# A change to a kernel

A Trainium2 kernel in Tile. Each change is traced through the code before it is run; then its result is given, and at the end why.

## The inputs

From the reference program:

~~~python
D_MODEL = 1024
BATCH = 1
SEQ = 128
DEPTH = 1
DEC_BATCH = 1
DEC_SEQ = 1024
PAST_LEN = 128
GRID_W = 64
HEAD_DIM = 64
N_HEADS_A = 8
N_KV_A = 2
N_HEADS_B = 8
N_KV_B = 2
WIDTH_A = N_HEADS_A * HEAD_DIM
WIDTH_B = N_HEADS_B * HEAD_DIM
MIX_WIDTH = WIDTH_A + WIDTH_B
KV_W_A = N_KV_A * HEAD_DIM
KV_W_B = N_KV_B * HEAD_DIM
SPLIT_SIZES = (WIDTH_A, KV_W_A, KV_W_A, WIDTH_A, WIDTH_B, KV_W_B, KV_W_B, WIDTH_B)
SPLIT_IDX = tuple(int(v) for v in np.cumsum(SPLIT_SIZES)[:-1])
IN_WIDTH = int(sum(SPLIT_SIZES))
Q_BLOCK = 128
WINDOW = 128
ROPE_THETA = 10000.0
EPS = 1e-6
NEG_INF = -1e30
kernel_name = "hybrid_parallel_gqa_window_diffusion_step"
_drawn_inputs = setup_inputs
def setup_inputs(seed: int = 0) -> dict:
    key = jax.random.key(seed)
    ks = jax.random.split(key, 20)
    f32 = jnp.float32
    nrm = lambda k, shape, s: jax.random.normal(k, shape, f32) * s
    return {
        "x_prompt": nrm(ks[0], (BATCH, SEQ, D_MODEL), 1.0),
        "x_sample": nrm(ks[1], (DEC_BATCH, DEC_SEQ, D_MODEL), 1.0),
        "cache_k_a": nrm(ks[2], (DEC_BATCH, DEPTH, PAST_LEN, N_KV_A, HEAD_DIM), 1.0),
        "cache_v_a": nrm(ks[3], (DEC_BATCH, DEPTH, PAST_LEN, N_KV_A, HEAD_DIM), 1.0),
        "cache_k_b": nrm(ks[4], (DEC_BATCH, DEPTH, PAST_LEN, N_KV_B, HEAD_DIM), 1.0),
        "cache_v_b": nrm(ks[5], (DEC_BATCH, DEPTH, PAST_LEN, N_KV_B, HEAD_DIM), 1.0),
        "c": nrm(ks[6], (DEC_BATCH, D_MODEL), 1.0),
        "c_ctx": nrm(ks[7], (D_MODEL,), 1.0),
        "w_mod": nrm(ks[8], (DEPTH, D_MODEL, 3 * D_MODEL), 0.02),
        "b_mod": nrm(ks[9], (DEPTH, 3 * D_MODEL), 0.02),
        "norm_gain": 1.0 + nrm(ks[10], (DEPTH, D_MODEL), 0.02),
        "w_in": nrm(ks[11], (DEPTH, D_MODEL, IN_WIDTH), D_MODEL ** -0.5),
        "qn_a": 1.0 + nrm(ks[12], (DEPTH, HEAD_DIM), 0.02),
        "kn_a": 1.0 + nrm(ks[13], (DEPTH, HEAD_DIM), 0.02),
        "qn_b": 1.0 + nrm(ks[14], (DEPTH, HEAD_DIM), 0.02),
        "kn_b": 1.0 + nrm(ks[15], (DEPTH, HEAD_DIM), 0.02),
        "sink_b": nrm(ks[16], (DEPTH, N_HEADS_B), 0.5),
        "w_out": nrm(ks[17], (DEPTH, MIX_WIDTH, D_MODEL), MIX_WIDTH ** -0.5),
    }
def setup_inputs(seed=0):
    import zlib
    import numpy as np
    out = dict(_drawn_inputs(seed))
    spreads = {}
    factors = {'cache_k_a': 8.0,
     'cache_v_a': 8.0,
     'cache_k_b': 7.668,
     'cache_v_b': 6.31,
     'norm_gain': 3.059,
     'qn_a': 8.0,
     'kn_a': 2.791,
     'qn_b': 8.0,
     'kn_b': 3.039,
     'sink_b': 8.0}
    for name, (base, spread) in spreads.items():
        noise = np.random.default_rng([zlib.crc32(name.encode()), seed]).standard_normal(out[name].shape)
        drawn = base * np.exp(spread * noise) if base else spread * noise
        out[name] = __import__('jax').numpy.asarray(drawn.astype(out[name].dtype))
    for name, factor in factors.items():
        out[name] = (out[name] * factor).astype(out[name].dtype)
    return out
~~~

## The kernel

This version passes the check below. Parts that the changes do not touch are left out, as marked.

~~~python
from contextlib import ExitStack
import numpy as np
import concourse.bass as bass
import concourse.tile as tile
from concourse import mybir
from concourse._compat import with_exitstack
F32 = mybir.dt.float32
F32R = mybir.dt.float32r
BF16 = mybir.dt.bfloat16
AF = mybir.ActivationFunctionType
ALU = mybir.AluOpType
AX = mybir.AxisListType
PSUM = bass.MemoryType.PSUM
DRAM = bass.MemoryType.DRAM
P = 128
D = 1024
KT = D // P
HD = 64
NT = 9
TOK = NT * P
NL = 8
GRID_W = 64
THETA = 10000.0
EPS = 1e-6
NEG = -1e30
CQ = {0: 0, 1: 1280}
CG = {0: 768, 1: 2048}
CKV = {0: 512, 1: 1792}
WRAW = 3
PROMPT_AT = 32
KS = (0, 1, 4, 5, 2, 3, 6, 7)
PL_DVE = (4,)
LAG = 3
LEAD = 4
EARLY = (0, 2)
LOADED = 4
NAT_AT = (0, 1, 2, 3)
NAT_FIRST = (0, 1, 2, 3)
MX_AT = (-4, -3, -2, -2, -1, 4, 5, 5, 7, 7, 8, 8)
MX_FIRST = (0, 1, 2, 2, 3, 4, 4, 5, 6, 6, 7, 8)
PH_DVE = 0
MX_END = 10
SPLIT_LAG = 2
WO_LATE = {12: 10, 13: 11, 11: 21, 14: 22, 15: 23}
LATE_RATE = 4
LATE_AT = (6, 7, 8, 9)
WO_STEPS = ((0, 4, 4), (1, 5, 5), (2, 6), (3, 7), (4, 8, 6), (5, 9), (6, 11), (7, 12, 10), (8, 13), (9, 14), (10, 16))
TURN = 2
PUT_LOW = 2
QUERY_AT = (0, 2, 3, 6)
PAD = 2
SECOND_FROM = 5
WARM = (8, 4)
LOADLEAD = 5
OUTRATE = 2.5
PADRATE = 3
POOL_LO = ("gb",)
NOG = 5
PES = 3
GATE_LATE = 2
END_AT = (1, 4, 6, 9)
PROMPT_END = (2, 4, 5, 7)
QTS = 5
PROMPT_LEAD = 4
EX_AT = (2, 2, 5)
ROWS_AT = (1, 1, 4, 6)
KV_ORDER = [0] + list(range(1, NT))
GATE_AT = (3, 7)
QUERY_LAST = (0, 1, 2, 4)
CACHE_AT = 8
VC_AT = 6
ONES_AT = 14
KEY_AT = (1, 3, 4)
KEY_TURN = 3
KEYS = 3
AHEAD = 3
THIRDS = [(0, 512), (512, 768), (768, TOK)]
GROUP = (1, 2, 4)
def place(t):
    return (t - 1) % NT
def in_order(tc, engines=None):
    last = {}
    for ins in tc.nc.cur_bb.bb.instructions:
        e = ins.engine
        if engines is not None and e not in engines:
            continue
        if e in last:
            tc.add_manual_dep(ins, last[e].name,
                              mybir.DependencyInfo(mybir.DependencyClass.NoSync, mybir.DependencyReason.DATA),
                              reason="in_order")
        last[e] = ins
@with_exitstack
def hybrid_step(ctx, tc, x_prompt, x_sample, cache_k_a, cache_v_a, cache_k_b, cache_v_b,
                cols, w_mod_ss, w_mod_g, b_mod, w_in, qn_a, kn_a, qn_b, kn_b, sink_b, w_out,
                k_ident, k_cos, k_sin, k_mask,
                y_prompt, y_sample, new_k_a, new_v_a, new_k_b, new_v_b):
    nc = tc.nc
    x_tile = [x_prompt[0]] + [x_sample[0, P * i : P * i + P, :] for i in range(NL)]
    y_tile = [y_prompt[0]] + [y_sample[0, P * i : P * i + P, :] for i in range(NL)]
    w_in, w_out = w_in[0], w_out[0]
    dram = ctx.enter_context(tc.tile_pool(name="dram", bufs=1, space=DRAM))
    q_dram = [[dram.tile([P, 1024], F32, name=f"qd{t}_{m}") for m in range(2)] for t in range(NT)]
    g_dram = dram.tile([16 * HD, TOK], F32, name="gd")
    gate_row = dram.tile([2, D], F32, name="gate_row")
    r_dram = [dram.tile([4, P], F32, name=f"rd{i}") for i in range(2 * NL)]
    agenda = {}
    now = [0]
    def later(n, f):
        agenda.setdefault(now[0] + n, []).append(f)
    def tick():
        now[0] += 1
        for f in agenda.pop(now[0], ()):
            f()
    ps = ctx.enter_context(tc.tile_pool(name="ps", bufs=1, space=PSUM))
    BANKS = {"A": 2, "B": 2, "C": 2, "D": 1, "E": 1}
    turn = {"mm": 0, "tr": 0}
    mm_tags = ["BAAB"]
    def bank(tag, name):
        return ps.tile([P, 512], F32, tag=tag, name=name, bufs=BANKS[tag])
    def bank_mm(name):
        turn["mm"] += 1
        return bank(mm_tags[0][turn["mm"] % len(mm_tags[0])], name)
    def bank_tr(name):
        turn["tr"] += 1
        return bank("DE"[turn["tr"] % 2], name)
    cst = ctx.enter_context(tc.tile_pool(name="cst", bufs=1))
    ident_r = cst.tile([P, P], F32R, name="ident_r")
    ident_b = cst.tile([P, P], BF16, name="ident_b")
    few = ctx.enter_context(tc.tile_pool(name="few", bufs=1, side="right"))
    sink = few.tile([P, 8], F32, name="sink")
    nsink = few.tile([P, 8], F32, name="nsink")
    mhalf = few.tile([P, 8], F32, name="mhalf")
    nc.vector.memset(mhalf, -0.5)
    m_nat = [few.tile([P, 4], F32R, name=f"m_nat{i}") for i in range(2)]
    diag = few.tile([4, 4], F32, name="diag")
    few.tile([P, 8], F32, name="pad0")
    def rsqrt_mean(pool, ss, n, width, name):
        ms = pool.tile([P, width], F32, tag="ms", name=f"ms_{name}")
        nc.vector.tensor_scalar(ms, ss, 1.0 / n, EPS, op0=ALU.mult, op1=ALU.add)
        r = pool.tile([P, width], F32, tag="rs", name=f"rs_{name}")
        nc.gpsimd.tensor_tensor(r, ms, mhalf[:, :width], op=ALU.pow)
        return r
    p1 = ExitStack()
    hp = ctx.enter_context(tc.tile_pool(name="hT", bufs=1))
    h_tile = {}
    for i, (a, b) in enumerate(THIRDS):
        for lo in range(2):
            for c in range(0, KT, GROUP[i]):
                h_tile[lo, i, c] = hp.tile([P, GROUP[i], b - a], F32R, tag=f"h{lo}{i}{c}", name=f"h{lo}_{i}_{c}")
    def h_at(lo, i, k, to):
        c = k - k % GROUP[i]
        return h_tile[lo, i, c][:, k - c, to]
    def third(ts):
        for i, (a, b) in enumerate(THIRDS):
            if a <= ts.start and ts.stop <= b:
                return i, slice(ts.start - a, ts.stop - a)
    sm = p1.enter_context(tc.tile_pool(name="sm", bufs=1))
    gain4 = sm.tile([P, 4, HD], F32, name="gain4")
    gsw4 = sm.tile([P, 4, HD], F32, name="gsw4")
    a_mod = sm.tile([P, KT, 2], F32, name="a_mod")
    b_col = sm.tile([P, KT, 2], F32, name="b_col")
    silc = sm.tile([P, 16], F32, name="silc")
    sm.tile([P, 16], F32, name="pad1")
    wrp = p1.enter_context(tc.tile_pool(name="wr", bufs=WRAW))
    wp = p1.enter_context(tc.tile_pool(name="w", bufs=8))
    class Weights:
        def __init__(self, cols, tag):
            self.pools = [(wrp, WRAW)] * KT
            self.cols, self.tag, self.hi, self.lo, self.raw = cols, tag, [], [], []
        def load(self):
            k = len(self.raw)
            if k == KT:
                return
            pool, bufs = self.pools[k]
            raw = pool.tile([P, 512], F32, tag="raw", name=f"raw{self.tag}_{k}", bufs=bufs)
            o = 0
            for c0, n in self.cols:
                nc.sync.dma_start(raw[:, o : o + n], w_in[P * k : P * k + P, c0 : c0 + n])
                o += n
            self.raw.append(raw)
        def load_all(self):
            for _ in range(sum(n for _, n in set(self.pools))):
                self.load()
        def split(self, eng=None):
            k = len(self.hi)
            h = wp.tile([P, 512], F32R, tag="whi", name=f"whi{self.tag}_{k}")
            l = wp.tile([P, 512], F32R, tag="wlo", name=f"wlo{self.tag}_{k}")
            nc.scalar.copy(h, self.raw[k])
            eng = eng or (nc.gpsimd if self.tag in POOL_LO and k % 2 else nc.vector)
            eng.tensor_tensor(l, self.raw[k], h, op=ALU.subtract)
            self.hi.append(h)
            self.lo.append(l)
            self.load()
    W_QA = Weights([(CQ[0], 512)], "qa")
    W_QB = Weights([(CQ[1], 512)], "qb")
    W_GA = Weights([(CG[0], 512)], "ga")
    W_KV = Weights([(CKV[0], 256), (CKV[1], 256)], "kv")
    W_GB = Weights([(CG[1], 512)], "gb")
    def project(out, w, t, k):
        i, tok = third(slice(P * place(t), P * place(t) + P))
        nc.tensor.matmul(out, h_at(0, i, k, tok), w.hi[k], start=(k == 0), stop=False)
        nc.tensor.matmul(out, h_at(0, i, k, tok), w.lo[k], start=False, stop=False)
        nc.tensor.matmul(out, h_at(1, i, k, tok), w.hi[k], start=False, stop=(k == KT - 1))
    def gate_products(out, w, ch, ts, k, first=True, last=True, part=None):
        cs = slice(P * ch, P * ch + P)
        if part != 1:
            gate_high(out, w, cs, ts, k, first)
        if part != 0:
            i, to = third(ts)
            nc.tensor.matmul(out, w.hi[k][:, cs], h_at(1, i, k, to), start=False, stop=(k == KT - 1 and last))
    def gate_high(out, w, cs, ts, k, first):
        i, to = third(ts)
        nc.tensor.matmul(out, w.hi[k][:, cs], h_at(0, i, k, to), start=(k == 0 and first), stop=False)
        nc.tensor.matmul(out, w.lo[k][:, cs], h_at(0, i, k, to), start=False, stop=False)
    beside = [0.0, 0.0, []]
    def block(out, mm, nxt, end):
        for half in range(2):
            tick()
            for k in range(4 * half, 4 * half + 4):
                mm(k)
                if end and k >= SPLIT_LAG:
                    nxt.split()
                beside[0] += beside[1]
                while beside[0] >= 1.0 and beside[2]:
                    beside[0] -= 1.0
                    beside[2].pop(0)()
        if end:
            for k in range(SPLIT_LAG):
                nxt.split()
    sg_tile = []
    def put_gates(pg, m, ch, ts):
        n = ts.stop - ts.start
        sg = sg_tile[-1](f"sg{m}_{ch}_{ts.start}")[:, 0:n]
        nc.scalar.activation(sg, pg, AF.Silu)
        r0 = 512 * m + P * ch
        (nc.scalar, nc.sync)[m].dma_start(g_dram[r0 : r0 + P, ts], sg)
    def put_pair(pg, ch):
        sg = sg_tile[-1](f"sgp{ch}")
        nc.scalar.activation(sg, pg, AF.Silu)
        nc.scalar.dma_start(g_dram[P * ch : P * ch + 2 * P, 512:768].rearrange("(c p) n -> p c n", p=P),
                            sg.rearrange("p (c n) -> p c n", c=2))
    def gates(w, m, nxt, thirds):
        pieces = [(ch, slice(a, b)) for a, b in thirds for ch in range(4)]
        for ch, ts in pieces:
            pg = bank_mm(f"pg{m}_{ch}_{ts.start}")[:, 0 : ts.stop - ts.start]
            block(pg, lambda k: gate_products(pg, w, ch, ts, k), nxt, nxt and (ch, ts) == pieces[-1])
            later(1, lambda pg=pg, ch=ch, ts=ts: put_gates(pg, m, ch, ts))
            yield
    FIRST = [1, 2, 3, 4, 5, 6]
    with tc.tile_pool(name="st", bufs=2, side="right") as st:
        ident = st.tile([P, P], F32, name="ident", bufs=1)
# ... lines 252 to 255 left out
        colt = st.tile([P, 48], F32, name="colt", bufs=1)
        nc.sync.dma_start(colt, cols)
        st.tile([P, 16], F32, name="pad3", bufs=1)
        wm = []
        def load_wm(j):
            w = st.tile([P, KT, 2, P], F32, tag="wm", name=f"wm{j}", bufs=3)
            for ks in (slice(0, 4), slice(4, 8)) if j == 0 else (slice(0, 8),):
                nc.sync.dma_start(w[:, ks], w_mod_ss[j][:, ks])
            wm.append(w)
        nc.scalar.activation(silc, colt[:, 0:16], AF.Silu)
        bsc1 = st.tile([P, 8], F32, name="bsc1", bufs=1)
        st.tile([P, 24], F32, name="pad4", bufs=1)
        nc.vector.tensor_scalar(bsc1, colt[:, 32:40], 1.0, None, op0=ALU.add)
        sil2 = silc.rearrange("p (c k) -> p k c", c=2)
        sil32 = st.tile([P, KT, 32], F32, name="sil32", bufs=1)
# ... lines 271 to 273 left out
        def modulate_rows(j):
            pm = pmod[j] = bank_tr(f"pm{j}")
            for k in range(KT):
                a = 32 * (k % 4)
                nc.tensor.matmul(pm[a : a + 32, 0:256], sil32[:, k, :], wm[j][:, k].rearrange("p s n -> p (s n)"),
                                 start=(k < 4), stop=(k >= 4), tile_position=(0, a))
            mrows[j] = st.tile([P, 256], F32, tag="mrows", name=f"mrows{j}")
            (nc.scalar.copy if j > 1 else nc.vector.tensor_copy)(mrows[j], pm[:, 0:256])
        def modulate(j):
            pm = pmod.pop(j)[:, 256:512]
            for s in range(2):
                cs = slice(P * s, P * s + P)
                nc.tensor.transpose(pm[:, cs], mrows[j][:, cs], ident)
            m4 = st.tile([P, 2, 2], F32, tag="m4", name=f"m4_{j}")
            nc.vector.tensor_reduce(m4, pm.rearrange("p (s g c) -> p s c g", s=2, c=32)[:, :, 0:2, :], axis=AX.X,
                                    op=ALU.add)
            nc.vector.tensor_scalar(a_mod[:, j, :], m4[:, 0], bsc1[:, j : j + 1], colt[:, 16 + j : 17 + j],
                                    op0=ALU.add, op1=ALU.mult)
            nc.vector.tensor_scalar(b_col[:, j, :], m4[:, 1], colt[:, 24 + j : 25 + j], None, op0=ALU.add)
        xn, rx, px = {}, {}, {}
        xT = st.tile([P, KT, TOK], F32, name="xT", bufs=1)
        def load_x(t):
            xn[t] = st.tile([P, D], F32, tag="xn", name=f"xn{t}", bufs=4)
            nc.sync.dma_start(xn[t], x_tile[t])
        def squares(t):
            sq = st.tile([P, D], BF16, tag="sq", name=f"sq{t}", bufs=1)
            ss = st.tile([P, 1], F32, tag="ss", name=f"ss{t}")
            nc.scalar.activation(sq, xn[t], AF.Square, accum_out=ss)
            ms = st.tile([P, 1], F32, tag="ms", name=f"msx{t}")
            nc.gpsimd.tensor_scalar(ms, ss, 1.0 / D, EPS, op0=ALU.mult, op1=ALU.add)
            rx[t] = st.tile([P, 1], F32, tag="rs", name=f"rsx{t}", bufs=4)
            nc.gpsimd.tensor_tensor(rx[t], ms, mhalf[:, 0:1], op=ALU.pow)
        def scaled(t):
            nc.vector.tensor_scalar(xn[t], xn[t], rx.pop(t), None, op0=ALU.mult)
        def turned_tile(t, tags, between=None):
            for c in range(2):
                if c and between:
                    between()
                px[t, c] = bank(tags[c], f"px{t}_{c}")
                for i in range(4):
                    k = 4 * c + i
                    nc.tensor.transpose(px[t, c][:, P * i : P * i + P], xn[t][:, P * k : P * k + P], ident)
        def keep(t, c, copy):
            at = slice(P * place(t), P * place(t) + P)
            copy(xT[:, 4 * c : 4 * c + 4, at], px.pop((t, c)).rearrange("p (k n) -> p k n", n=P))
        def modulated(j, t0, n, cond):
            w = P * n
            dst = slice(P * place(t0), P * place(t0) + w)
            i, to = third(dst)
            a, b = (x[:, j, cond : cond + 1] for x in (a_mod, b_col))
            hf = st.tile([P, 512], F32, tag="hf", name=f"hf{j}_{t0}", bufs=3)
            nc.scalar.activation(h_at(0, i, j, to), xT[:, j, dst], AF.Identity, scale=a, bias=b)
            nc.vector.tensor_scalar(hf[:, :w], xT[:, j, dst], a, b, op0=ALU.mult, op1=ALU.add)
            nc.gpsimd.tensor_tensor(h_at(1, i, j, to), hf[:, :w], h_at(0, i, j, to), op=ALU.subtract)
# ... lines 328 to 339 left out
        def warm(n):
            idle = bank("D", "idle")
            for _ in range(n):
                nc.tensor.matmul(idle, ident_b, ident_b.unsqueeze(1).to_broadcast([P, 4, P]), start=True, stop=True)
        second = [x for k in range(KT) for x in ((k, 7, 2, 0), (k, 0, 1, 1))]
        def first_gates(ch, k, part=None):
            gate_products(big[ch], W_GA, ch, slice(0, 512), k, part=part)
        def next_gates(ch, k):
            o = 256 * (ch % 2)
            gate_products(small[ch // 2][:, o : o + 256], W_GA, ch, slice(512, 768), k, ch % 2 == 0, ch % 2 == 1)
        def more():
            if second:
                modulated(*second.pop(0))
# ... lines 353 to 374 left out
        warm(WARM[1])
        big = [bank("AABB"[ch], f"pg0_{ch}_f") for ch in range(4)]
        sg_tile.append(lambda n: st.tile([P, 512], F32, tag="sg", name=n))
        rest = {3: 7, 4: 8, 5: 0}
        for j in range(1, KT + 2):
# ... lines 380 to 387 left out
            if j == 2:
                turned_tile(6, "CC")
                for c in range(2):
                    keep(6, c, copies[c])
                small = [bank("C", f"pg0_{ch}_s") for ch in (0, 2)]
                for k in range(2):
                    modulated(k, 5, 2, 0)
# ... lines 395 to 418 left out
            if j == 1:
                turned_tile(5, "DE")
                for c in range(2):
                    keep(5, c, copies[c])
            if j in rest:
                turned_tile(rest[j], "DE")
                for c in range(2):
                    keep(rest[j], c, copies[c])
# ... lines 427 to 433 left out
            if KT - 2 <= j < KT:
                raw = st.tile([P, KT, 2, P], F32, tag="wm", name=f"raw_qa{j}", bufs=3).rearrange(
# ... lines 436 to 446 left out
        for _ in gates(W_GA, 0, W_QA, THIRDS[2:]):
# ... lines 448 to 460 left out
    def rope_products(pool, qn, nh, tab_c, tab_s, t, name, bufs=2):
        cb = tab_c[:, t - 1, :].unsqueeze(1).to_broadcast([P, nh, HD])
        ra = pool.tile([P, nh, HD], F32, tag="ra", name=f"ra_{name}", bufs=bufs)
        nc.vector.tensor_tensor(ra, qn, cb, op=ALU.mult)
        rb = pool.tile([P, nh, HD], F32, tag="rb", name=f"rb_{name}", bufs=bufs)
        rv = rb.rearrange("p h (b s f) -> p h b s f", s=2, f=16)
        qv = qn.rearrange("p h (b s f) -> p h b s f", s=2, f=16)
        sv = tab_s[:, t - 1, :].rearrange("p (b s f) -> p b s f", s=2, f=16)
        for s in range(2):
            nc.vector.tensor_tensor(rv[:, :, :, s, :], qv[:, :, :, 1 - s, :],
                                    sv[:, :, s, :].unsqueeze(1).to_broadcast([P, nh, 2, 16]), op=ALU.mult)
        return ra, rb
    def rope_tables(pool, which, wait):
        out = []
        for n, src, g in (("tcos", k_cos, gain4), ("tsin", k_sin, gsw4)):
            tab = pool.tile([P, NL, HD], F32, name=f"{n}{which}", bufs=1)
            nc.sync.dma_start(tab, src)
            later(wait, lambda tab=tab, g=g: nc.vector.tensor_tensor(
                tab, tab, g[:, which, :].unsqueeze(1).to_broadcast([P, NL, HD]), op=ALU.mult))
            out.append(tab)
        return out
    with tc.tile_pool(name="qt", bufs=2, side="right") as qt:
        for w in (W_QB, W_KV):
            w.pools = [(qt, KT)] * KT
        sil32 = qt.tile([P, KT, 32], F32, name="sil32g", bufs=1)
# ... lines 486 to 488 left out
        def gate_sum(n, pg):
            for a in range(0, P, 32):
                nc.vector.tensor_tensor(bg[n], pg[a : a + 2], bg[n], op=ALU.add)
            nc.sync.dma_start(gate_row[:, 512 * n : 512 * n + 512], bg[n])
        def gate_rows(n):
            pg = bank_mm(f"pgate{n}")
            for k in range(KT):
                a = 32 * (k % 4)
                nc.tensor.matmul(pg[a : a + 32], sil32[:, k, :], wg[2 * n + k // 4][:, k % 4, :],
                                 start=(k < 4), stop=(k >= 4), tile_position=(0, a))
            later(1, lambda: gate_sum(n, pg))
        def load_wg(i):
            n, b = divmod(i, 2)
            wg.append(qt.tile([P, 4, 512], F32, tag="wg", name=f"wg{i}"))
            nc.sync.dma_start(wg[i], w_mod_g[512 * b : 512 * b + 512, 512 * n : 512 * n + 512].rearrange(
                "(k p) n -> p k n", p=P))
        def query(pq, m, t, tabs, n=1):
# ... lines 506 to 508 left out
            def squares():
                sq = qt.tile([P, 8, HD], F32, tag="sq", name=f"sq{nm}")
                nc.scalar.activation(sq, pqv, AF.Square)
                ss = qt.tile([P, 8], F32, tag="ss", name=f"ss{nm}")
                nc.vector.tensor_reduce(ss, sq, axis=AX.X, op=ALU.add)
                v["r"] = rsqrt_mean(qt, ss, HD, 8, nm)
            def scale():
                qn = qt.tile([P, 8, HD], F32, tag="qn", name=f"qn{nm}")
                nc.vector.tensor_tensor(qn, pqv, v["r"].unsqueeze(2).to_broadcast([P, 8, HD]), op=ALU.mult)
                v["qn"] = qn
                if t:
                    v["rot"] = rope_products(qt, qn, 8, *tabs[m], t, nm)
            def rotated():
                qf = qt.tile([P, 4, 2, HD], F32, tag="qf", name=f"qf{nm}", bufs=3)
                out = qf.rearrange("p h g d -> p g h d")
                pair = lambda a: a.rearrange("p (g h) d -> p g h d", g=2)
                if t:
                    nc.vector.tensor_tensor(out, *(pair(a) for a in v["rot"]), op=ALU.add)
                else:
                    nc.vector.tensor_tensor(
                        out, pair(v["qn"]), gain4[:, 2 * m, :].unsqueeze(1).unsqueeze(1).to_broadcast([P, 2, 4, HD]),
                        op=ALU.mult)
                v["qf"] = qf
            def turned():
                ptq = bank_tr(f"pt{nm}")
                for h in range(4):
                    nc.tensor.transpose(ptq[:, P * h : P * h + P], v["qf"][:, h].rearrange("p g d -> p (g d)"),
                                        ident_r.bitcast(F32))
                qo = [qt.tile([P, 512], F32R, tag=f"qo{i}", name=f"qo{i}{nm}") for i in range(2)]
                nc.scalar.copy(qo[0], ptq)
                put(qo[0], 0)
                later(1, lambda: low(ptq, qo))
            def low(ptq, qo):
                nc.vector.tensor_tensor(qo[1], ptq, qo[0], op=ALU.subtract)
                later(PUT_LOW, lambda: put(qo[1], 1))
            def put(part, i):
                for g in range(2):
                    nc.scalar.dma_start(q_dram[t][m][64 * i : 64 * i + 64, 512 * g : 512 * g + 512],
                                       part[64 * g : 64 * g + 64].bitcast(F32))
# ... lines 548 to 550 left out
        for m in range(2):
            w, nxt = ((W_QA, W_QB), (W_QB, W_KV))[m]
            ts = list(range(1, NT)) + [0]
            for t in ts:
# ... lines 555 to 557 left out
                if (m, t) in ((0, ts[-2]), (1, ts[GATE_AT[0]])):
# ... lines 559 to 561 left out
                    if n == 0:
                        bgt = qt.tile([34, 512], F32, name="bg", bufs=1)
# ... lines 564 to 572 left out
        vc = wrp.tile([P, 512], F32, tag="raw", name="vc")[:, 0:256].rearrange("p (m g d) -> p m g d", m=2, g=2)
# ... lines 574 to 583 left out
    kv = ctx.enter_context(tc.tile_pool(name="kv", bufs=1, side="right"))
    kha = kv.tile([P, 2, 9, P], F32R, name="kha")
    kla = kv.tile([68, 2, 9, P], F32R, name="kla")
    khb = kv.tile([P, 2, 12, P], F32R, name="khb")
    klb = kv.tile([P, 2, 12, P], F32R, name="klb")
    khp = kv.tile([P, 4, P], F32R, name="khp")
    klp = kv.tile([P, 4, P], F32R, name="klp")
    v_hi = kv.tile([P, 2, 20, 2, HD], F32R, name="v_hi")
    v_lo = kv.tile([P, 20, HD], F32R, name="v_lo")
    POS = [0, 2, 3, 5, 6, 8, 9, 11]
    def window(t):
        return (0 if t == 1 else POS[t - 2]), (12 if t == NL else POS[t] + 1)
    def split_values(src, j):
        nc.vector.tensor_tensor(v_lo[:, j : j + 2, :], src[:, 0], v_hi[:, 0, j : j + 2, 0, :], op=ALU.subtract)
        nc.vector.tensor_tensor(v_hi[:, 1, j : j + 2, 1, :], src[:, 1], v_hi[:, 1, j : j + 2, 0, :], op=ALU.subtract)
    with tc.tile_pool(name="kt", bufs=2) as kt:
        W_GB.pools[WRAW : WRAW + 2] = [(kt, 2)] * 2
        sg_tile.append(lambda n: kt.tile([P, 512], F32, tag="kh", name=n, bufs=KEYS))
# ... lines 602 to 609 left out
        for n, src in (("kcos", k_cos), ("ksin", k_sin)):
            tabs.append(kt.tile([P, NL, HD], F32, name=n, bufs=1))
            nc.sync.dma_start(tabs[-1], src)
        def two(a):
            return a.unsqueeze(2).to_broadcast([P, 4, 2, HD])
        def put_keys(k2, blk, idx, nm, n):
            def turned():
# ... lines 617 to 624 left out
                else:
# ... lines 626 to 632 left out
                    else:
                        at = POS[blk - 1]
                        nc.scalar.copy(khb[:, :, at, :], p4[:, 2:4])
                        low.append((klb[:, :, at, :], p4[:, 2:4], khb[:, :, at, :]))
                later(1, lambda: [nc.vector.tensor_tensor(*a, op=ALU.subtract) for a in low])
            later(n + KEY_TURN, turned)
        def put_values(src, t):
            j = 2 * t if t else 18
            nc.scalar.copy(v_hi[:, :, j : j + 2, 0, :], src)
            later(1, lambda: split_values(src, j))
        def key(pk, t, idx):
# ... lines 644 to 646 left out
            def squares():
                sq = kt.tile([P, 2, 2, HD], F32, tag="sq", name=f"sq{nm}", bufs=1)
                nc.scalar.activation(sq, pkv[:, :, 0], AF.Square)
                ss = kt.tile([P, 4], F32, tag="ss", name=f"ss{nm}")
                nc.vector.tensor_reduce(ss, sq.rearrange("p m g d -> p (m g) d"), axis=AX.X, op=ALU.add)
                v["r"] = rsqrt_mean(kt, ss, HD, 4, nm)
                put_values(pkv[:, :, 1], t)
                if t == 0:
                    vn = kt.tile([P, 4, HD], F32, name="vn", bufs=1).rearrange("p (m g) d -> p m g d", m=2)
                    nc.scalar.copy(vn, pkv[:, :, 1])
                    for m in range(2):
                        nc.sync.dma_start((new_v_a, new_v_b)[m][0, 0], vn[:, m])
            def scale():
                kn = kt.tile([P, 4, HD], F32, tag="kn", name=f"kn{nm}", bufs=1)
                for m in range(2):
                    for g in range(2):
                        i = 2 * m + g
                        nc.vector.scalar_tensor_tensor(kn[:, i], pkv[:, m, 0, g], v["r"][:, i : i + 1],
                                                       gain4[:, 2 * m + 1, :], op0=ALU.mult, op1=ALU.mult)
                v["kn"] = kn
                if t:
                    v["rot"] = rope_products(kt, kn, 4, *tabs, t, nm, 1)
            def final():
                k2 = kt.tile([P, 4, 2, HD], F32, tag="kh", name=f"k2{nm}", bufs=KEYS)
                if t:
                    nc.vector.tensor_tensor(k2, *(two(a) for a in v["rot"]), op=ALU.add)
                else:
                    nc.vector.tensor_copy(k2, two(v["kn"]))
                    for m in range(2):
                        nc.sync.dma_start((new_k_a, new_k_b)[m][0, 0], k2[:, 2 * m : 2 * m + 2, 0])
                put_keys(k2, t if t else -1, idx, nm, 0)
                tick_now()
            for d, f in zip(KEY_AT, (squares, scale, final)):
                later(d, f)
        def tick_now():
            for f in agenda.pop(now[0], ()):
                f()
        def cached():
            k2 = kt.tile([P, 4, 2, HD], F32, tag="kh", name="k2c", bufs=KEYS)
            nc.scalar.copy(k2, two(kc))
            put_keys(k2, 0, 0, "c", 0)
            tick_now()
# ... lines 689 to 702 left out
        later(1, lambda: sg_tile.append(lambda n: wrp.tile([P, 512], F32, tag="raw", name=n)))
        mm_tags[0] = "BC"
        for _ in range(4):
            next(gb)
    qs = ctx.enter_context(tc.tile_pool(name="qs", bufs=2, side="right"))
    qs.tile([P, 8], F32, name="pad2", bufs=1)
    qp = ctx.enter_context(tc.tile_pool(name="qp", bufs=2, side="right"))
    units = [(t, m, g) for t in range(1, NT) for g in range(2) for m in range(2)]
    units[PROMPT_AT:PROMPT_AT] = [(0, m, g) for g in range(2) for m in range(2)]
    NU = len(units)
# ... lines 713 to 715 left out
    def u_load(i):
        t, m, g = units[i]
        more = i % QTS > 3
        qt_ = (qp2[0] if more else qp).tile([P, 512], F32R, tag="qt", name=f"qt{i}", bufs=QTS - 4 if more else 4)
        nc.sync.dma_start(qt_.bitcast(F32), q_dram[t][m][:, 512 * g : 512 * g + 512])
        qtile[i] = qt_
    def max_items(i):
        t, m, g = units[i]
        out = []
        def item(h, b):
            if h == 0 and b == 0:
                mxtile[i] = qs.tile([P, 4, 3], F32, tag="mx", name=f"mx{i}", bufs=3)
            mx = mxtile[i]
            lhs = qtile[i][:, P * h : P * h + P]
            pm = bank("A", f"pmx{i}_{h}_{b}")
            if t == 0:
                for h in range(4):
                    hs = slice(P * h, P * h + P)
                    nc.tensor.matmul(pm[:, hs], qtile[i][:, hs], khp[:, g, :], start=True, stop=True)
                nc.vector.tensor_reduce(mx[:, :, 0], pm.rearrange("p (h n) -> p h n", h=4), axis=AX.X, op=ALU.max)
            else:
                nc.tensor.matmul(pm[:, 0:384], lhs, kha[:, g, 3 * b : 3 * b + 3, :], start=True, stop=True)
                nc.vector.tensor_reduce(mx[:, h, b : b + 1], pm[:, 0:384], axis=AX.X, op=ALU.max)
        def finish():
            qb_ = qp.tile([68, 512], F32R, tag="qb", name=f"qb{i}", bufs=2)
            nc.sync.dma_start(qb_[0:64, :].bitcast(F32), q_dram[t][m][0:64, 512 * g : 512 * g + 512])
            qbtile[i] = qb_
            mx = mxtile.pop(i)
            mn = m_nat[i // 2 % 2]
            if t > 0:
                m4 = qs.tile([P, 4], F32, tag="m4", name=f"m4{i}", bufs=3)
                nc.vector.tensor_reduce(m4, mx, axis=AX.X, op=ALU.max)
            else:
                m4 = mx[:, :, 0]
            nc.vector.tensor_scalar(mn, m4, -1.0, None, op0=ALU.mult)
            later(TURN, transpose)
        def transpose():
            pt = bank("A", f"ptm{i}")
            nc.tensor.transpose(pt[0:4, 0:P].bitcast(F32R), m_nat[i // 2 % 2], ident_r)
            nc.vector.tensor_tensor(qbtile[i][64:68, :].rearrange("p (h n) -> p h n", h=4),
                                    pt[0:4, 0:P].unsqueeze(1).to_broadcast([4, 4, P]),
                                    diag.unsqueeze(2).to_broadcast([4, 4, P]), op=ALU.mult)
        for h in range(4 if t else 1):
            for b in range(3 if t > 0 else 1):
                out.append(lambda h=h, b=b: item(h, b))
        return out, finish
    def weight_items(i):
        t, m, g = units[i]
        v = {}
        def small(name):
            return qs.tile([P, 4], F32, tag=name, name=f"{name}{i}")
        def first(n):
            if t:
                penat[i] = qp2[0].tile([P, 4, 512], F32, tag="pen", name=f"pen{i}")[:, :, 0:n]
            else:
                penat[i] = w3.tile([P, 512], F32, tag="pe", name=f"pen{i}", bufs=PES).rearrange(
                    "p (h n) -> p h n", h=4)
            for x in ("nm", "sum", "ex", "inv"):
                v[x] = small(x)
        def exp(h, s, scale):
            nc.scalar.activation(penat[i][:, h], s, AF.Exp, bias=v["nm"][:, h : h + 1], scale=scale,
                                 accum_out=v["sum"][:, h : h + 1])
        def item(h):
# ... lines 779 to 782 left out
            lhs = qtile[i][:, P * h : P * h + P]
            s = bank("A", f"sn{i}_{h}")[:, 0:n]
            nc.tensor.matmul(s, lhs, khb[:, g, p0:p1_, :], start=True, stop=False)
            nc.tensor.matmul(s, lhs, klb[:, g, p0:p1_, :], start=False, stop=True)
# ... lines 787 to 790 left out
        def prompt():
            first(P)
            s = bank("A", f"sn{i}")
            for h in range(4):
                hs = slice(P * h, P * h + P)
                nc.tensor.matmul(s[:, hs], qtile[i][:, hs], khp[:, 2 + g, :], start=True, stop=False)
                nc.tensor.matmul(s[:, hs], qtile[i][:, hs], klp[:, 2 + g, :], start=False, stop=True)
            mx = small("mx4")
            nc.vector.tensor_reduce(mx, s.rearrange("p (h n) -> p h n", h=4), axis=AX.X, op=ALU.max)
            nc.vector.scalar_tensor_tensor(v["nm"], mx, -1.0, nsink[:, 4 * g : 4 * g + 4], op0=ALU.mult, op1=ALU.min)
            for h in range(4):
                exp(h, s[:, P * h : P * h + P], 1.0)
        def finish():
            nc.gpsimd.tensor_tensor(v["ex"], v["nm"], sink[:, 4 * g : 4 * g + 4], op=ALU.add)
            if t:
                later(EX_AT[0], sinks)
                later(EX_AT[1], total)
                later(EX_AT[2], divide)
            else:
                sinks()
                later(1, total)
                later(1, divide)
        def sinks():
            nc.scalar.activation(v["ex"], v["ex"], AF.Exp)
        def total():
            nc.gpsimd.tensor_tensor(v["sum"], v["sum"], v["ex"], op=ALU.add)
        def divide():
            nc.vector.reciprocal(v["inv"], v["sum"])
            if t == 0:
                for h in range(4):
                    nc.vector.tensor_scalar(penat[i][:, h], penat[i][:, h], v["inv"][:, h : h + 1], None, op0=ALU.mult)
                return
            later(ROWS_AT[0], turned)
            later(ROWS_AT[1], put)
            later(ROWS_AT[2], rows)
            later(ROWS_AT[3], lambda: nc.gpsimd.tensor_tensor(sgl[i], sgl[i], v["rows"], op=ALU.mult))
        def turned():
            v["pt"] = bank("A", f"pti{i}")[0:4, 0:P]
            nc.tensor.transpose(v["pt"], v["inv"], ident_r.bitcast(F32))
        def put():
            iv = spare[0:4, 512 : 512 + P]
            nc.scalar.copy(iv, v["pt"])
            nc.sync.dma_start(r_dram[i // 2], iv)
        def rows():
            v["rows"] = spare[:, 512:768].rearrange("p (c n) -> p c n", c=2)
            for s in range(2):
                nc.sync.dma_start(v["rows"][HD * s : HD * s + HD],
                                  r_dram[i // 2].rearrange("(c s) n -> s c n", s=2)[s : s + 1].to_broadcast([HD, 2, P]))
        return ([lambda h=h: item(h) for h in range(4)] if t else [prompt]), finish
    wo_raw, wo_parts, wo_big = {}, {}, {}
    STAGE = {0: (1, 0, 7), 1: (0, 0, 7), 2: (1, 0, 6), 3: (0, 0, 6), 4: (1, 0, 7), 5: (0, 0, 7), 6: (1, 0, 7),
             7: (0, 1, 6), 8: (1, 1, 6), 9: (1, 1, 4), 10: (0, 1, 6)}
    def h_slot(lo, i, c, name):
        t = hp.tile([P, GROUP[i], THIRDS[i][1] - THIRDS[i][0]], F32R, tag=f"h{lo}{i}{c}", name=name)
        return t.rearrange("p k n -> p (k n)")
    def load_wo(i, pool=None):
        n, k = divmod(i, KT)
        if i in STAGE:
            wo_raw[i] = h_slot(*STAGE[i], f"wraw{i}").bitcast(F32)
        else:
            wo_raw[i] = pool.tile([P, 512], F32, tag="yt", name=f"wraw{i}")
        nc.sync.dma_start(wo_raw[i], w_out[P * k : P * k + P, 512 * n : 512 * n + 512])
    def wo_place(lo, i):
        if i < 8:
            return h_slot(lo, 0, i, f"wo{lo}_{i}")
        if i < 12:
            return h_slot(lo, 1, 2 * (i - 8), f"wo{lo}_{i}")
        a, o = divmod(4 * lo + i - 12, 3)
        if a not in wo_big:
            wo_big[a] = h_slot(a // 2, 2, 4 * (a % 2), f"wo_big{a}")
        return wo_big[a][:, 512 * o : 512 * o + 512]
    def split_wo(i):
        raw = wo_raw.pop(i)
        hi, lo = (wo_place(j, i) for j in range(2))
        wo_parts[i] = hi, lo
        nc.vector.tensor_copy(hi, raw)
        (nc.gpsimd if i % 2 else nc.vector).tensor_tensor(lo, raw, hi, op=ALU.subtract)
    mask = qp.tile([P, 512], BF16, name="mask", bufs=1)
    mask32 = wrp.tile([P, 512], F32, tag="raw", name="mask32")
# ... lines 870 to 873 left out
    for i in EARLY:
        items, end = max_items(i)
        beside[2] += items + [end]
    beside[:2] = 0.0, (len(beside[2]) + 0.5) / 56
    def wo_step(i, *then):
        split_wo(i)
        for j in then:
            load_wo(j)
    for i in range(4):
        load_wo(i)
    for i, at, *then in WO_STEPS:
        later(at, lambda i=i, then=then: wo_step(i, *then))
    ogp = ctx.enter_context(tc.tile_pool(name="ogp", bufs=NOG, side="right"))
    kept = {}
    def keep(k):
        for lo, src in enumerate((W_GB.hi[k], W_GB.lo[k])):
            if k % 2 == 0:
                kept[lo, k // 2] = ogp.tile([P, 2, P], F32R, tag=("ogh", "ogl")[lo], name=f"kept{lo}_{k}")
            nc.scalar.copy(kept[lo, k // 2][:, k % 2], src[:, 384:512])
# ... lines 893 to 906 left out
    qp2.append(ctx.enter_context(tc.tile_pool(name="qp2", bufs=1, side="right")))
    w3 = ctx.enter_context(tc.tile_pool(name="w3", bufs=4, side="right"))
    spare, gate = None, None
    def open_spare():
        nonlocal spare, gate
        spare = h_slot(1, 2, 4, "spare").bitcast(F32)
        wo_big[2] = h_slot(1, 2, 0, "wo_big2")
        gate = spare[:, 0:512], wo_big[2].bitcast(F32)[:, 1024:1536]
        for n in range(2):
            nc.sync.dma_start(gate[n], gate_row[0:1, 512 * n : 512 * n + 512].to_broadcast([P, 512]))
    late_gate = []
    def late_product(w, x, k, n):
        if n == 8:
            open_spare()
        if n == 0:
            late_gate.append(bank("D", "pgl")[:, 0:384])
        nc.tensor.matmul(late_gate[0], kept[w, k // 2][:, k % 2], h_at(x, 2, k, slice(0, 384)), start=n == 0, stop=n == 23)
        if n == 23:
            for a, b, tag in ((0, 256, "ogh"), (256, 384, "ogl")):
                late_gate.append((a, b, ogp.tile([P, 2, P], F32, tag=tag, name=f"sg{tag}").rearrange("p c n -> p (c n)")))
    def late_exp():
        for a, b, sg in late_gate[1:]:
            nc.scalar.activation(sg[:, 0 : b - a], late_gate[0][:, a:b], AF.Exp, scale=-1.0)
    def late_quotient(n):
        a, b, sg = late_gate[1 + n // 2]
        o = P * (n % 2)
        nc.vector.tensor_scalar(sg[:, o : o + P], sg[:, o : o + P], 1.0, None, op0=ALU.add)
        nc.vector.reciprocal(sg[:, o : o + P], sg[:, o : o + P])
        nc.vector.tensor_tensor(sg[:, o : o + P], late_gate[0][:, a + o : a + o + P], sg[:, o : o + P], op=ALU.mult)
        if a + o + P == b:
            nc.sync.dma_start(g_dram[512 + 3 * P : 512 + 4 * P, 768 + a : 768 + b], sg[:, 0 : b - a])
    lateq = [(0, 1, k) for k in (4, 5, 6, 7, 0, 1, 2, 3)] + [(w, 0, k) for k in range(KT) for w in range(2)]
    lateq = [lambda n=n, a=a: late_product(*a, n) for n, a in enumerate(lateq)]
    w2 = ctx.enter_context(tc.tile_pool(name="w2", bufs=2, side="right"))
    def blocks(t, m, g):
        if t == 0:
            k = (khp[:, g, :], klp[0:68, g, :]) if m == 0 else 0
            return [(k, v_hi[:, m, 18 + g], v_lo[:, 18 + g, :])]
        if m == 0:
            return [((kha[:, g, b, :], kla[:, g, b, :]), v_hi[:, 0, 2 * b + g], v_lo[:, 2 * b + g, :]) for b in range(9)]
        p0, p1_ = window(t)
        at = {p: b + 1 for b, p in enumerate(POS)}
        return [(p - p0, v_hi[:, 1, 2 * at.get(p, 0) + g], None) for p in range(p0, p1_)]
    pvb, og = {}, {}
    nsl = [0]
    outq, held = [], [0]
    def load_gate(i):
        if i < NU:
            t, m, g = units[i]
            sgl[i] = w2.tile([P, 2, P], F32, tag="sgl", name=f"sgl{i}")
            h0 = HD * (8 * m + 4 * g)
            nc.sync.dma_start(
                sgl[i], g_dram[h0 : h0 + 4 * HD, P * place(t) : P * place(t) + P].rearrange("(c p) n -> p c n", p=P))
    def parts_tiles(i, b):
        return [w3.tile([P, 512], F32R, tag=n, name=f"{n}{i}_{b}") for n in ("ph", "pl")]
    def scores(i, b, blk):
        t, m, g = units[i]
        s = bank("B", f"st{i}_{b}")
        ph, pl = parts_tiles(i, b)
        if m == 1:
            o = P * blk[0]
            for h in range(4):
                nc.tensor.transpose(s[:, P * h : P * h + P], penat[i][:, h, o : o + P], ident_r.bitcast(F32))
            nc.scalar.copy(ph, s)
            later(1, lambda: nc.vector.tensor_tensor(pl, s, ph, op=ALU.subtract))
            return ph, pl
        kh, kl = blk[0]
        nc.tensor.matmul(s, kh, qtile[i], start=True, stop=False)
        nc.tensor.matmul(s, kl, qbtile[i], start=False, stop=True)
        pe = w3.tile([P, 512], F32, tag="pe", name=f"pe{i}_{b}", bufs=PES)
        nc.scalar.activation(pe, s, AF.Exp)
        if i == 0 and b < PH_DVE:
            nc.vector.tensor_copy(ph, pe)
        else:
            nc.scalar.copy(ph, pe)
        if b in PL_DVE:
            later(1, lambda: nc.vector.tensor_tensor(pl, pe, ph, op=ALU.subtract))
        else:
            nc.gpsimd.tensor_tensor(pl, pe, ph, op=ALU.subtract)
        return ph, pl
    def values(i, b, last, blk, ph, pl):
        t, m, g = units[i]
        _, vh, vl = blk
        if b == 0:
            pvb[i] = bank("C", f"pv{i}")
        pv = pvb[i]
        two = vh.rearrange("p s d -> p (s d)")
        nc.tensor.matmul(pv, two, ph, start=(b == 0), stop=False)
        if m == 0:
            nc.tensor.matmul(pv[0:64, :], vl, ph, start=False, stop=False)
        nc.tensor.matmul(pv, two, pl, start=False, stop=last)
        if not last:
            return
        v = {}
        def inverse():
            v["rs"] = w2.tile([64, 512], F32, tag="rs", name=f"rs{i}", bufs=1)
            if m == 1:
                nc.scalar.copy(v["rs"], pv[64:128, :])
                return
            nc.scalar.activation(v["rs"], pv[64:128, :], AF.Ln)
            nc.scalar.activation(v["rs"], v["rs"], AF.Exp, scale=-1.0)
        def gated():
            rs = v["rs"]
            o = 768 + 256 * (i % 3)
            of = spare[:, o : o + 256].rearrange("p (c n) -> p c n", c=2)
            pvv = pv[0:64, :].rearrange("p (c s n) -> p c s n", s=2, n=P)
            srv = rs.rearrange("p (c s n) -> p c s n", s=2, n=P)
            for s in range(2):
                nc.vector.tensor_tensor(of[64 * s : 64 * s + 64], pvv[:, :, s, :], srv[:, :, s, :],
                                        op=ALU.add if m else ALU.mult)
            nc.gpsimd.tensor_tensor(of, of, sgl.pop(i), op=ALU.mult)
            later(GATE_LATE, lambda: load_gate(i + 2))
            v["of"] = of
        def parts():
            while held[0] == NOG:
                outq.pop(0)()
            held[0] += 1
            oh = ogp.tile([P, 2, P], F32R, tag="ogh", name=f"ogh{i}")
            ol = ogp.tile([P, 2, P], F32R, tag="ogl", name=f"ogl{i}")
            nc.scalar.copy(oh, v["of"])
            og[t, 2 * m + g] = oh, ol
            later(1, lambda: nc.gpsimd.tensor_tensor(ol, v["of"], oh, op=ALU.subtract))
        ends = END_AT if t else PROMPT_END
        for n, f in zip(ends, (inverse, gated, parts)):
            later(n, f)
        if m == 1:
            later(ends[3], lambda: outq.extend(out_items(t, g)))
    po, yt, gt = {}, {}, {}
    def load_sum(t, n):
        hs = slice(512 * n, 512 * n + 512)
        yt[n] = w2.tile([P, 512], F32, tag="yt", name=f"yt{t}_{n}")
        nc.sync.dma_start(yt[n], x_tile[t][:, hs])
        gt[n] = gate[n]
        if t == 0:
            gt[n] = w3.tile([P, 512], F32, tag="pe", name=f"gt{n}", bufs=PES)
            nc.sync.dma_start(gt[n], gate_row[1:2, hs].to_broadcast([P, 512]))
    def out_items(t, g):
        last = t == units[-1][0]
        def mm(n, k, p):
            if k == KS[0] and p == 0:
                po[n] = bank("DE"[n], f"po{t}_{n}")
            if n == 0 and k == KS[4] and p == 0:
                for j in range(2):
                    load_sum(t, j)
            oh, ol = (a[:, k % 2, :] for a in og[t, k // 2])
            a, lo = ((oh, 0), (oh, 1), (ol, 0))[p]
            nc.tensor.matmul(po[n], a, wo_parts[KT * n + k][lo], start=(k == KS[0] and p == 0),
                             stop=(k == KS[-1] and p == 2))
            if n == 1 and k % 2 == 1 and p == 2:
                held[0] -= 1
            if k == KS[-1] and p == 2:
                for q in (slice(0, 256), slice(256, 512)) if last and n else (slice(0, 512),):
                    nc.vector.tensor_tensor(po[n][:, q], po[n][:, q], gt[n][:, q], op=ALU.mult)
                    nc.vector.tensor_tensor(yt[n][:, q], po[n][:, q], yt[n][:, q], op=ALU.add)
                    nc.sync.dma_start(y_tile[t][:, 512 * n + q.start : 512 * n + q.stop], yt[n][:, q])
        ks = KS[4 * g : 4 * g + 4]
        return [lambda n=n, k=k, p=p: mm(n, k, p)
                for kk in ((ks[:2], ks[2:]) if last else (ks,)) for n in range(2) for k in kk for p in range(3)]
    slots, start = [], []
    for i in range(NU):
        start.append(len(slots))
        bl = blocks(*units[i])
        slots += [(i, b, b == len(bl) - 1, blk) for b, blk in enumerate(bl)]
        slots += [None] * (PAD - len(bl))
    due = {}
    def put(s, f):
        due.setdefault(s, []).append(f)
    for i, (t, m, g) in enumerate(units):
        if i in EARLY:
            continue
        if m == 0:
            items, done = max_items(i)
            at, end = [start[i - 2] + a for a in (MX_AT if i > 2 else MX_FIRST)], start[i - 2] + MX_END
            if t == 0:
                end = start[i] - LEAD
                at = [end - 1]
        else:
            items, done = weight_items(i)
            at = [start[i - 1] + j for j in (NAT_AT if i > 1 else NAT_FIRST)] if t else [start[i] - PROMPT_LEAD]
            end = at[-1] + 1
        if i >= LOADED:
            first = max(start[i - QTS + 1] - 1, at[0] - LOADLEAD, 0)
            assert first < at[0] or first == 0, (i, first, at)
            put(first, lambda i=i: u_load(i))
        for s, f in zip(at, items):
            put(s, f)
        put(end, done)
    credit, live, late = 0.0, [], 0.0
    load_gate(0)
    load_gate(1)
    for s in range(len(slots) + LAG + PROMPT_END[3]):
        tick()
        if s < len(slots):
            live.append((slots[s], slots[s] and scores(slots[s][0], slots[s][1], slots[s][3])))
        for n, at in WO_LATE.items():
            if s == at:
                load_wo(n, w2)
                later(3, lambda n=n: split_wo(n))
        if s in LATE_AT:
            n = LATE_AT.index(s)
            late_quotient(n - 1) if n else late_exp()
        for f in due.get(s, ()):
            f()
        rate = OUTRATE if s < len(slots) and slots[s] else PADRATE
        credit = min(credit + rate, 6.0) if outq else 0.0
        while outq and credit >= 1.0:
            outq.pop(0)()
            credit -= 1.0
        late += LATE_RATE
        while lateq and late >= 1.0:
            lateq.pop(0)()
            late -= 1.0
        if s >= LAG and live:
            slot, parts = live.pop(0)
            if slot:
                values(*slot, *parts)
    for f in outq:
        f()
    in_order(tc)
def _consts():
    f = np.float32
    inv = (f(THETA) ** (-np.arange(16, dtype=f) / f(16))).astype(f)
    tok = np.arange(NL * P)
    row = (tok // GRID_W).astype(f)
    col = (tok % GRID_W).astype(f)
    ar, ac = row[:, None] * inv[None, :], col[:, None] * inv[None, :]
    ang = np.concatenate([ar, ar, ac, ac], axis=-1).astype(np.float64)
    sign = np.concatenate([-np.ones(16), np.ones(16)] * 2)
    lay = lambda a: np.ascontiguousarray(a.astype(f).reshape(NL, P, HD).transpose(1, 0, 2))
# ... lines 1136 to 1146 left out
def _layout(c, c_ctx, norm_gain, b_mod, w_mod):
    cols = np.concatenate([a.reshape(-1, P) for a in (c, c_ctx, norm_gain, b_mod)]).T
    w = w_mod[0].reshape(KT, P, 3, KT, P)
    ss = np.stack([w[:, :, 1], w[:, :, 0]], axis=2).transpose(3, 1, 0, 2, 4)
    return {"cols": cols, "w_mod_ss": ss, "w_mod_g": w_mod[0][:, 2 * D :]}
_INS = ["x_prompt", "x_sample", "cache_k_a", "cache_v_a", "cache_k_b", "cache_v_b", "cols", "w_mod_ss", "w_mod_g",
        "b_mod", "w_in", "qn_a", "kn_a", "qn_b", "kn_b", "sink_b", "w_out"]
_OUTS = [((1, 128, 1024), "float32"), ((1, 1024, 1024), "float32")] + [((1, 1, 128, 2, 64), "float32")] * 4
def kernel(**inputs):
# ... lines 1156 to 1165 left out
    for name, a in given.items():
        a = _np.ascontiguousarray(a)
        arrays[f"in_{name}_dram"] = a
        args.append(nc.dram_tensor(f"in_{name}_dram", a.shape, _mybir.dt.from_np(a.dtype), kind="ExternalInput").ap())
    for i, (shape, dtype) in enumerate(_OUTS):
        dt = _mybir.dt.from_np(_np.dtype(dtype))
        args.append(nc.dram_tensor(f"out_{i}_dram", shape, dt, kind="ExternalOutput").ap())
# ... lines 1173 to 1177 left out
~~~

## The check

Each version is built for the chip and then run in the instruction-level simulator with its race detector on. The run must end, and the outputs must be finite and agree with the reference within bounds. A version can fail by a data race, a semaphore race, a deadlock, NaN or inf, wrong values, a read of memory that it has not written, or a refusal by the build. The simulator fills memory that was never written with NaN and refuses most reads of bytes that still belong to an earlier tile. Tile gives a tile its slot at its first write; tiles of one tag take their slots in the order in which the code first writes them, while other ready work may be reordered; a deadlock over slots is found when the kernel is built. The race detector takes semaphore waits and drains, with what follows from them, as order. Queue order serves between TensorE's matmuls and transposes, except in the row-tile case below; on another engine it does not order a compute instruction's write after an earlier compute instruction's read, whatever the distance. It also counts as data races, when nothing orders them, two engines on one PSUM bank and 32-partition quadrant, reads included; two matmuls from different row tiles of one tiling mode into one bank and quadrant; and two Pool instructions in which different Q7 cores both read or both write the same 16 partitions, the cores being counted from each operand's start partition. A wait on an engine's compute instruction covers its earlier compute instructions. Most reads of SBUF or PSUM bytes last written under another tensor's name are refused, padding included.

## Change 1, to the kernel above

~~~diff
--- before.py
+++ after.py
@@ -39,11 +39,11 @@
 MX_AT = (-4, -3, -2, -2, -1, 4, 5, 5, 7, 7, 8, 8)
 MX_FIRST = (0, 1, 2, 2, 3, 4, 4, 5, 6, 6, 7, 8)
 PH_DVE = 0
-MX_END = 10
+MX_LEAD = 3
 SPLIT_LAG = 2
-WO_LATE = {12: 10, 13: 11, 11: 21, 14: 22, 15: 23}
-LATE_RATE = 4
-LATE_AT = (6, 7, 8, 9)
+WO_LATE = {12: 20, 13: 22, 11: 33, 14: 35, 15: 37}
+LATE_RATE = 8
+LATE_AT = (3, 4, 5, 6)
 WO_STEPS = ((0, 4, 4), (1, 5, 5), (2, 6), (3, 7), (4, 8, 6), (5, 9), (6, 11), (7, 12, 10), (8, 13), (9, 14), (10, 16))
 TURN = 2
 PUT_LOW = 2
@@ -62,6 +62,7 @@
 PROMPT_END = (2, 4, 5, 7)
 QTS = 5
 PROMPT_LEAD = 4
+VALUES_A = (33, 35)
 EX_AT = (2, 2, 5)
 ROWS_AT = (1, 1, 4, 6)
 KV_ORDER = [0] + list(range(1, NT))
@@ -988,7 +989,7 @@
         t, m, g = units[i]
         _, vh, vl = blk
         if b == 0:
-            pvb[i] = bank("C", f"pv{i}")
+            pvb[i] = bank("A" if i in VALUES_A else "C", f"pv{i}")
         pv = pvb[i]
         two = vh.rearrange("p s d -> p (s d)")
         nc.tensor.matmul(pv, two, ph, start=(b == 0), stop=False)
@@ -1044,7 +1045,7 @@
         last = t == units[-1][0]
         def mm(n, k, p):
             if k == KS[0] and p == 0:
-                po[n] = bank("DE"[n], f"po{t}_{n}")
+                po[n] = bank(("DB" if last else "DE")[n], f"po{t}_{n}")
             if n == 0 and k == KS[4] and p == 0:
                 for j in range(2):
                     load_sum(t, j)
@@ -1076,7 +1077,7 @@
             continue
         if m == 0:
             items, done = max_items(i)
-            at, end = [start[i - 2] + a for a in (MX_AT if i > 2 else MX_FIRST)], start[i - 2] + MX_END
+            at, end = [start[i - 2] + a for a in (MX_AT if i > 2 else MX_FIRST)], start[i] - MX_LEAD
             if t == 0:
                 end = start[i] - LEAD
                 at = [end - 1]
~~~

### Trace

1. Hunks in the diff's order:
- `MX_END = 10` becomes `MX_LEAD = 3`. `WO_LATE` moves the loads of weights 12, 13, 11, 14, 15 from s = 10, 11, 21, 22, 23 to s = 20, 22, 33, 35, 37 (pool `w2`, tag `yt`, 2 slots). `LATE_RATE` goes from 4 to 8 and `LATE_AT` becomes 3..6 (PSUM tag D; `spare`, `wo_big[2]`).
- `VALUES_A = (33, 35)` is new.
- In `values`, `pv` of units 33 and 35 takes tag A instead of C.
- In `out_items`, `po[1]` of the last t takes tag B instead of E.
- `end` of a maximum unit becomes `start[i] - MX_LEAD` (`m_nat`, `qb`, tag A `ptm`).

2. Slot numbers. With t = 1..8, `units` has 32 entries, and the prompt units are 32..35. An m=0 unit has 9 blocks. `window(1)` is (0, 3), so unit 1 has 3 blocks; t = 2..7 give 4 each, and t = 8 gives 3. So start[0..4] = 0, 9, 12, 21, 24, and t = 2 has 24, 33, 37, 46. Further on, start[28] = 180, start[30] = 192, start[32..35] = 204, 206, 208, 210, and there are 212 slots. `values` of slot j runs at s = j + 3.

3. `MX_LEAD`. For i = 4, end = 24 - 3 = 21, and the last item is at 12 + 8 = 20. For i = 6, end = 34, with the last item at 32. For i = 30, end = 189, with the last item at 188. Does `transpose` precede `scores`? `later(TURN, transpose)` runs in the tick of start[i] - 1, before the scores at start[i]. The `qb` tag has 2 slots, so qb of unit i follows that of unit i-4, last read by its block 8 before start[i-2]. No fault.

4. `LATE_RATE`. Eight products run at each of s = 0, 1, 2. n = 8 falls at s = 1, and `open_spare` is called there after all eight products with x = 1 (n = 0..7) were issued. n = 23 is at s = 2 and fills `late_gate[1:]`. `late_exp` at s = 3 and the quotients at 4, 5, 6 follow. Earliest use of `spare`: the items of unit 1 end at s = 4 and `put` comes later still; `gated` is first called at 11 + 4 = 15. `wo_big[0]` replaces `h_tile[0,2,0]` only at the split of weight 12, long after the products. Tile orders these dependencies, so this holds.

5. `VALUES_A`. Late users of tag A in code order: pmx34 at s = 203, ptm34 at tick 206, sn35 at 206 (due), then pv33 at 209 and pv35 at 213. With two banks, pv33 needs ptm34's bank, whose reader is the multiply into `qbtile` issued at 206. pv35 needs sn35's bank, whose readers are the reduce and four Exp at 206. Neither reader depends on later work. No other A tile is written after pv35.

6. `po[1]` in B. `out_items(0, 0)` enters `outq` at 209 + 7 = 216. The last score tile is st35_0 at s = 210, so po0_1 takes st34_0's bank, whose reader is the Exp issued at 208. `units[-1][0]` is 0, so `last` means the prompt. This closes.

7. `WO_LATE`, first question: is each weight split before its use is traced? Unit 1's last block is slot 11, so its values are at 14 and `out_items(1, 0)` is queued at 14 + 9 = 23. Weight 12 is first used by item 18, at 2.5 items a slot: s = 30. Its split is in tick 23. Weight 13: split at tick 25, used at s = 31. Queue empty after s = 32. Unit 3 has slots 21..23, values at 26, so `out_items(1, 1)` is queued at tick 35. Weights 11, 14, 15 are used at items 15, 18, 21: s = 41, 42, 43. Their splits are at ticks 36, 38, 40. No missing entry of `wo_parts`.

8. `WO_LATE`, second question: who else uses tag `yt` in `w2`? `load_sum` does: `yt[n] = w2.tile([P, 512], F32, tag="yt", ...)`, with bufs = 2. It is called when `n == 0 and k == KS[4] and p == 0`. KS[4] = 2 is the first k of `ks` for g = 1, so it is the very first item of `out_items(1, 1)`. At s = 33 and 34 `outq` is empty and credit is 0; at s = 35 credit is 2.5 and two items are popped. So `load_sum(1, 0)` and `load_sum(1, 1)` run at s = 35, after the `WO_LATE` loop of the same s.

First writes of the tag, in code order: wraw12 (20), wraw13 (22), wraw11 (33), wraw14 (35), yt1_0 (35), yt1_1 (35), wraw15 (37). In the earlier version all five raw tiles came by s = 23, before any yt.

9. What frees a slot for wraw15? The two tiles before it, yt1_0 and yt1_1, replace wraw11 and wraw14 (freed by splits at ticks 36 and 38, no obstacle found). Both slots are then held by yt1_0 and yt1_1. yt1_0 is released only after its last accessor, `nc.sync.dma_start(y_tile[t][...], yt[n][:, q])`, traced with item 11 of the list. 12 items need s - 34 >= 4.8, so that is s = 39. yt1_1's store comes with item 23, at s = 44.

10. Can the stores overtake the load of wraw15? Both are `nc.sync.dma_start`. The load is traced at s = 37, the stores at 39 and 44. `in_order(tc)` with `engines=None` adds an edge from every instruction to the previous one of its engine, so the sync queue must keep trace order. The load of wraw15 therefore waits for a slot that only a store behind it on the same queue can free. yt1_1 is worse: its final add also needs weight 15 itself, through item 21. The cycle has no way out: wraw15 load → release of yt1_0 → store of yt1_0 → wraw15 load.

11. Could wraw15 take another slot? `load_wo(n, w2)` gives tag `yt`, and 15 is not in `STAGE`. The pool is `bufs=2` and the tile call gives no other count. First writes of one tag also keep code order, so wraw15 cannot go before yt1_0.

12. Left-out parts touch `item`, `query`, `put_keys` and others; the `yt` cycle of steps 8 to 10 does not depend on them. Weighing: the bank moves, the late-gate timing and `MX_LEAD` hold. The slot cycle over `yt` is fixed by the trace order and met on every schedule, and it should be found while the kernel is built. Forecast: deadlock.

Verdict before the run: it deadlocks (chance of passing: 4 in 100).

### Result

The version deadlocked.

~~~text
DeadlockException: Deadlock detected!
Tile wraw15_4182 (needed by I-4183, InstDMACopy from kernel.py::853) is waiting for a slot of tag 'yt' of pool 'w2' (bufs=2); all of that tag's slots are held by yt1_0_4133, yt1_1_4135.
Tile pmx8_2_0_4304 (needed by I-4305, InstMatmult from kernel.py::738) is waiting for a slot of tag 'A' of pool 'ps' (bufs=2); all of that tag's slots are held by pmx8_1_2_4283, sn7_3_4257.
If the tiles on a line above must be live at the same time, raise bufs= for their tag or give some of them another tag.
  line 1174, in kernel: with _tile.TileContext(nc) as tc:
~~~

## Trying a fix

Steps 8 to 10 found it: `wraw15`, loaded at s = 37, waits for a `yt` slot of `w2` held by `yt1_0` and `yt1_1`, whose stores sync issues later. The repair must load and split every raw tile before `load_sum` at s = 35.

~~~diff
--- before.py
+++ after.py
@@ -42,5 +42,5 @@
 MX_LEAD = 3
 SPLIT_LAG = 2
-WO_LATE = {12: 20, 13: 22, 11: 33, 14: 35, 15: 37}
+WO_LATE = {12: 20, 13: 22, 11: 28, 14: 30, 15: 32}
 LATE_RATE = 8
 LATE_AT = (3, 4, 5, 6)
~~~

Splits of 11, 14 and 15 fall at ticks 31, 33 and 35. Thus `wraw15` at s = 32 follows the split freeing its slot, and both `yt` tiles follow the last splits. Their destinations are free by then. The tag A wait probably followed from VectorE blocked at the split of 15. The main risk is a hidden second fault in the bank moves or left-out lines; the count over `yt` itself closes. Chance of passing: 86 in 100.

The patched version passed the check.

The run confirms that moving the late loads closes the cycle; it was not run on a chip, and it does not test the move of each weight alone. The patch cures the fault and gives up five steps of delay for 11, 14 and 15. "must load and split every raw tile" asks too much: a split may follow `load_sum` if nothing it needs waits behind. A separate tag for the raw tiles is another place to break the cycle; it was not run.

## Why change 1 failed

The rule is that a load must not wait for a slot that only an instruction behind it on its own queue can free. It comes from the code (`bufs=2`, `in_order`) and the stated slot behaviour. Before the change `15: 23` protected these lines: every raw tile had been written and its split traced before unit 3's list could call `load_sum`.

On a chip. The build stops while the instructions are being ordered, so no program exists and nothing reaches a chip.

The trace in hindsight. The forecast was right. Steps 8 to 10 decided it and hold. The slot counts and item times in steps 2, 7 and 9 recount correctly.

Step 4 is false in a side remark: "the items of unit 1 end at s = 4". The items run at s = 0 to 3, and `finish` is at 4. Its "Earliest use of `spare`" also misses the `gate[0]` load issued inside `open_spare` at s = 1. Neither changes the finding.

The bank moves, `MX_LEAD` and the late-gate timing that steps 3 to 6 closed also stand in the patched version, which passed. No deciding step rested on left-out lines.

To carry over. When a load into a shared tag is moved later, list that tag's first writes in code order, and find for each load the earlier tile whose slot it waits for. Check that no instruction needed to free that slot stands behind the waiting load on a queue held in order, or waits for one that does.
